# A change to a kernel

A Trainium2 kernel in Tile. Each change is traced through the code before it is run; then its result is given, and at the end why.

## The inputs

From the reference program:

~~~python
D_MODEL = 1024
BATCH = 1
SEQ = 2048
DEPTH = 1
GLA_HEADS = 4
GLA_DK = D_MODEL // 16
GLA_DV = D_MODEL // 8
GLA_WIDTH = GLA_HEADS * GLA_DV
GLA_GATE_RANK = 16
GLA_GATE_TAU = 16.0
GLA_CHUNK = 64
SWA_Q_HEADS = 8
SWA_KV_HEADS = 2
SWA_HEAD_DIM = D_MODEL // 16
SWA_WIDTH = SWA_Q_HEADS * SWA_HEAD_DIM
WINDOW = 128
SWA_BLOCK = 128
ROPE_THETA = 10000.0
RMS_EPS = 1e-6
D_MIX = GLA_WIDTH + SWA_WIDTH
COL_SIZES = (
    GLA_HEADS * GLA_DK,
    GLA_HEADS * GLA_DK,
    GLA_WIDTH,
    GLA_GATE_RANK,
    GLA_WIDTH,
    SWA_WIDTH,
    SWA_KV_HEADS * SWA_HEAD_DIM,
    SWA_KV_HEADS * SWA_HEAD_DIM,
    SWA_WIDTH,
)
D_IN = (4 * GLA_HEADS * GLA_DK // 2) + 2 * GLA_WIDTH + GLA_GATE_RANK + 2 * SWA_WIDTH + 2 * SWA_KV_HEADS * SWA_HEAD_DIM
kernel_name = "hymba_gla_swa_sink_adaln"
_drawn_inputs = setup_inputs
def setup_inputs(seed: int = 0) -> dict:
    key = jax.random.key(seed)
    ks = jax.random.split(key, 16)
    f32 = jnp.float32
    x = jax.random.normal(ks[0], (BATCH, SEQ, D_MODEL), f32)
    c = jax.random.normal(ks[1], (BATCH, D_MODEL), f32)
    offsets = jax.random.randint(ks[2], (BATCH, 1), 0, 4096, dtype=jnp.int32)
    positions = jnp.arange(SEQ, dtype=jnp.int32)[None, :] + offsets
    w_ada = jax.random.normal(ks[3], (DEPTH, D_MODEL, 3 * D_MODEL), f32) * (0.5 * D_MODEL ** -0.5)
    gate_bias = jnp.concatenate([jnp.zeros((2 * D_MODEL,), f32), jnp.ones((D_MODEL,), f32)])
    b_ada = gate_bias[None, :] + 0.02 * jax.random.normal(ks[4], (DEPTH, 3 * D_MODEL), f32)
    g_norm = 1.0 + 0.02 * jax.random.normal(ks[5], (DEPTH, D_MODEL), f32)
    w_in = jax.random.normal(ks[6], (DEPTH, D_MODEL, D_IN), f32) * (D_MODEL ** -0.5)
    w_decay = jax.random.normal(ks[7], (DEPTH, GLA_GATE_RANK, GLA_HEADS * GLA_DK), f32) * (GLA_GATE_RANK ** -0.5)
    b_decay = 0.1 * jax.random.normal(ks[8], (DEPTH, GLA_HEADS * GLA_DK), f32)
    g_gla_head = 1.0 + 0.02 * jax.random.normal(ks[9], (DEPTH, GLA_WIDTH), f32)
    sinks = 0.5 * jax.random.normal(ks[10], (DEPTH, SWA_Q_HEADS), f32)
    w_out = jax.random.normal(ks[11], (DEPTH, D_MIX, D_MODEL), f32) * (D_MIX ** -0.5)
    g_final = 1.0 + 0.02 * jax.random.normal(ks[12], (D_MODEL,), f32)
    return {"x": x, "c": c, "positions": positions, "w_ada": w_ada, "b_ada": b_ada,
            "g_norm": g_norm, "w_in": w_in, "w_decay": w_decay, "b_decay": b_decay,
            "g_gla_head": g_gla_head, "sinks": sinks, "w_out": w_out, "g_final": g_final}
def setup_inputs(seed=0):
    import zlib
    import numpy as np
    out = dict(_drawn_inputs(seed))
    spreads = {}
    factors = {'g_norm': 2.837, 'b_decay': 2.716, 'g_gla_head': 21.148, 'sinks': 64.0, 'g_final': 8.244}
    for name, (base, spread) in spreads.items():
        noise = np.random.default_rng([zlib.crc32(name.encode()), seed]).standard_normal(out[name].shape)
        drawn = base * np.exp(spread * noise) if base else spread * noise
        out[name] = __import__('jax').numpy.asarray(drawn.astype(out[name].dtype))
    for name, factor in factors.items():
        out[name] = (out[name] * factor).astype(out[name].dtype)
    return out
~~~

## The kernel

This version passes the check below. Parts that the changes do not touch are left out, as marked.

~~~python
from contextlib import ExitStack
import concourse.bass as bass
import concourse.tile as tile
from concourse import mybir
from concourse._compat import with_exitstack
from concourse.masks import make_identity
F32 = mybir.dt.float32
F32R = mybir.dt.float32r
I32 = mybir.dt.int32
AF = mybir.ActivationFunctionType
ALU = mybir.AluOpType
AX = mybir.AxisListType
PSUM = bass.MemoryType.PSUM
DRAM = bass.MemoryType.DRAM
P = 128
D = 1024
S = 2048
KT = D // P
HALF = 1024
NB = 512
TPH = HALF // P
EPS = 1e-6
TAU = 16.0
GQ, GK, GV, GA, GZ, SQ, SK, SV, SZ = 0, 256, 512, 1024, 1040, 1552, 2064, 2192, 2320
SLOTS = [
    ("qk0", ((GQ, 128), (GK, 128))),
    ("gz0", ((GZ, 256),)),
    ("gv0", ((GV, 256), (GA, 16))),
    ("qk1", ((GQ + 128, 128), (GK + 128, 128))),
    ("gz1", ((GZ + 256, 256),)),
    ("gv1", ((GV + 256, 256),)),
    ("kv", ((SK, 128), (SV, 128))),
    ("sz0", ((SZ, 256),)),
    ("sq0", ((SQ, 256),)),
    ("sq1", ((SQ + 256, 256),)),
    ("sz1", ((SZ + 256, 256),)),
]
SLOT_N = {n: sum(w for _, w in ps) for n, ps in SLOTS}
SLOT_O = {}
_o = 0
for _n, _ in SLOTS:
    SLOT_O[_n] = _o
# ... lines 43 to 48 stand in the diff
PI_C = (6.28125, 0.0019350051879882812, 3.019813448190689e-07, 1.0253376273028358e-11)
PI_F = (6.28125, 0.001934051513671875, 1.255422830581665e-06, 2.430840251310684e-10)
PI_MAX = 3.1415925
@with_exitstack
def layer_kernel(ctx, tc, x, xT, w_ada, w_gate, b_cols, b_gate, g_cols, c_cols, pos, inv_freq,
                 w_in, w_dec, g_head, sinks, w_out, g_fin, out):
    nc = tc.nc
    V, A, G, T, SY = nc.vector, nc.scalar, nc.gpsimd, nc.tensor, nc.sync
    def pool(name, bufs, space=None):
        kw = {} if space is None else {"space": space}
        return ctx.enter_context(tc.tile_pool(name=name, bufs=bufs, **kw))
    ctx2 = ExitStack()
# ... lines 61 to 67 stand in the diff
    mixd = dram.tile([P, 8, S], F32, name="mixd")
    def f(ap):
        return ap.bitcast(F32)
    def chain(prev, cur):
        if prev is not None:
            tc.add_manual_dep(
                cur.ins if hasattr(cur, "ins") else cur,
                (prev.ins if hasattr(prev, "ins") else prev).name,
                mybir.DependencyInfo(mybir.DependencyClass.NoSync, mybir.DependencyReason.DATA),
                reason="bank order",
            )
        return cur
    ident = const.tile([P, P], F32, name="ident")
    make_identity(nc, ident)
    ones = const.tile([P, P], F32, name="ones")
# ... lines 83 to 95 stand in the diff
    b_sb = const.tile([P, KT, 2], F32, name="b_sb")
    SY.dma_start(b_sb, b_cols)
    g_sb = const.tile([P, KT], F32, name="g_sb")
    SY.dma_start(g_sb, g_cols)
    def load_small():
        gh = const.tile([P, 4], F32, name="gh")
        A.dma_start(gh, g_head)
        sk = const.tile([P, 8], F32, name="sk")
# ... lines 104 to 111 stand in the diff
        sin = const.tile([P, 16, 32], F32, name="sin")
        pi_t = tmp.tile([P, 16], I32, name="pos_i", tag="posi", bufs=1)
        A.dma_start(pi_t, pos)
        fr = tmp.tile([P, 32], F32, name="fr", tag="fr", bufs=1)
        A.dma_start(fr, inv_freq.broadcast_to([P, 32]))
        pf = tmp.tile([P, 16], F32, name="pos_f", tag="posf", bufs=1)
        V.tensor_copy(pf, pi_t)
        n = tmp.tile([P, NB], F32, name="rn", tag="rn", bufs=1)
        r = tmp.tile([P, NB], F32, name="rr", tag="rr", bufs=1)
        l = sin.rearrange("p a b -> p (a b)")
        V.tensor_tensor(r.rearrange("p (a b) -> p a b", a=16),
                        pf.unsqueeze(2).broadcast_to([P, 16, 32]),
                        fr.unsqueeze(1).broadcast_to([P, 16, 32]), ALU.mult)
        V.tensor_scalar(n, r, INV_2PI / COARSE, MAGIC, op0=ALU.mult, op1=ALU.add)
        V.tensor_scalar(n, n, MAGIC, COARSE, op0=ALU.subtract, op1=ALU.mult)
        V.scalar_tensor_tensor(r, n, -PI_C[0], r, op0=ALU.mult, op1=ALU.add)
        V.scalar_tensor_tensor(r, n, -PI_C[1], r, op0=ALU.mult, op1=ALU.add)
        V.tensor_scalar(l, n, PI_C[2], None, op0=ALU.mult)
        V.scalar_tensor_tensor(l, n, PI_C[3], l, op0=ALU.mult, op1=ALU.add)
        V.tensor_scalar(n, r, INV_2PI, MAGIC, op0=ALU.mult, op1=ALU.add)
        V.tensor_scalar(n, n, MAGIC, None, op0=ALU.subtract)
        for p_ in PI_F:
            V.scalar_tensor_tensor(r, n, -p_, r, op0=ALU.mult, op1=ALU.add)
        V.tensor_tensor(r, r, l, ALU.subtract)
        V.tensor_scalar(n, r, INV_2PI, MAGIC, op0=ALU.mult, op1=ALU.add)
        V.tensor_scalar(n, n, MAGIC, None, op0=ALU.subtract)
        for p_ in PI_F:
            V.scalar_tensor_tensor(r, n, -p_, r, op0=ALU.mult, op1=ALU.add)
        V.tensor_scalar(r, r, PI_MAX, -PI_MAX, op0=ALU.min, op1=ALU.max)
# ... lines 141 to 143 left out
        last = A.activation(cf, r, AF.Sin, scale=0.5)
        V.tensor_tensor(cf, cf, cf, ALU.mult)
        V.tensor_scalar(cf, cf, -2.0, 1.0, op0=ALU.mult, op1=ALU.add)
        table = chain(last, A.preload_act_table_set("natural_log_exp_and_others"))
        chain(last0, table)
        return cos, sin, table
    begin = ctx2.enter_context(tc.tile_pool(name="begin2", bufs=1))
    cos, sin, table = rope_tables(begin)
    s_c = const.tile([P, KT], F32, name="s_c")
    chain(table, A.activation(s_c, c_sb, AF.Exp, scale=-1.0))
    V.tensor_scalar(s_c, s_c, 1.0, None, op0=ALU.add)
    V.reciprocal(s_c, s_c)
    V.tensor_tensor(s_c, s_c, c_sb, ALU.mult)
    amul = const.tile([P, KT], F32, name="amul")
    ashift = const.tile([P, KT], F32, name="ashift")
    def ada_cols(j):
        wa = begin.tile([P, KT, 2, P], F32, name=f"wa{j}", tag="wa", bufs=2)
        SY.dma_start(wa, w_ada[:, j])
        acc = begin.tile([P, 2, P], F32, name=f"acc{j}", tag="acc", bufs=2)
        V.tensor_scalar(acc, wa[:, 0], s_c[:, 0:1], None, op0=ALU.mult)
        for k in range(1, KT):
            V.scalar_tensor_tensor(acc, wa[:, k], s_c[:, k:k + 1], acc, op0=ALU.mult, op1=ALU.add)
        pm = att.tile([P, NB], F32, name=f"pm{j}", tag="att")
        for i in range(2):
            T.matmul(pm[:, i:i + 1], acc[:, i], ones[:, 0:1], start=True, stop=True)
        V.tensor_tensor(ashift[:, j:j + 1], pm[:, 0:1], b_sb[:, j, 0:1], ALU.add)
        t1 = begin.tile([P, 1], F32, name=f"adt{j}", tag="adt", bufs=2)
        V.tensor_tensor(t1, pm[:, 1:2], b_sb[:, j, 1:2], ALU.add)
        V.tensor_scalar(amul[:, j:j + 1], t1, 1.0, g_sb[:, j:j + 1], op0=ALU.add, op1=ALU.mult)
    def late_rows():
        acc = [keep.tile([P, NB], F32, name=f"gate{i}", tag="qk0", bufs=2) for i in range(2)]
        gfs = [keep.tile([P, NB], F32, name=f"gf{i}", tag="qk1", bufs=2) for i in range(2)]
# ... lines 176 to 197 stand in the diff
        o = SLOT_O[name]
# ... lines 199 to 208 stand in the diff
            V.tensor_tensor(lo[:, k:e, :n], r_, f(hi[:, k:e, :n]), ALU.subtract)
        if by_k:
            return hi, lo, part
        for k in range(0, KT, step):
            part(k)
        return hi, lo
    def mm3(ps, lh, ll, rh, rl, first, last):
        T.matmul(ps, lh, rh, start=first, stop=False)
        T.matmul(ps, lh, rl, start=False, stop=False)
        T.matmul(ps, ll, rh, start=False, stop=last)
    hh = [None] * KT
# ... lines 220 to 229 stand in the diff
            hh[j] = hp.tile([P, HALF], F32R, name=f"hh0_{j}", tag="hh")
            hl[j] = hp.tile([P, HALF], F32R, name=f"hl0_{j}", tag="hl")
            xt = begin.tile([P, HALF], F32, name=f"xt0_{j}", tag="xt0", bufs=KT)
            (SY if j % 2 == 0 else A).dma_start(xt, xT[j * P:(j + 1) * P, 0:HALF])
            xt0.append(xt)
            sq = begin.tile([P, HALF], F32, name=f"sq{j}", tag="sq", bufs=3)
            A.activation(sq, xt, AF.Square)
            for i in range(2):
                T.matmul(ps[i], ones, sq[:, i * NB:(i + 1) * NB], start=(j == 0), stop=(j == KT - 1))
        r = begin.tile([P, HALF], F32, name="rstd0", tag="rstd", bufs=1)
        for i in range(2):
            sl = slice(i * NB, (i + 1) * NB)
            A.activation(r[:, sl], ps[i], AF.Ln, bias=eps_c, scale=1.0 / D)
            A.activation(r[:, sl], r[:, sl], AF.Exp, scale=-0.5)
        rstd[0] = r
# ... lines 245 to 276 stand in the diff
        A.activation(e, e, AF.Ln, bias=1.0)
        V.scalar_tensor_tensor(e, z, 0.0, e, op0=ALU.min, op1=ALU.subtract)
    def gate_evac(ps, z, g=None):
        A.copy(z, ps)
        e = tmp.tile([P, NB], F32, name="ge", tag="ge", bufs=1)
        log_sigmoid(z, e)
        A.activation(e, e, AF.Exp)
        if g is None:
            G.tensor_tensor(z, z, e, ALU.mult)
        else:
            V.scalar_tensor_tensor(z, z, g, e, op0=ALU.mult, op1=ALU.mult)
    def rope(dst, src, nh, t):
        r2 = tmp.tile([P, nh, 64], F32, name="rope2", tag="rope2")
        V.tensor_tensor(dst.rearrange("p h (a b) -> p (h a) b", a=2),
                        src.rearrange("p h (a b) -> p (h a) b", a=2),
                        cos[:, t].unsqueeze(1).broadcast_to([P, 2 * nh, 32]), ALU.mult)
        V.scalar_tensor_tensor(r2[:, :, 0:32], src[:, :, 32:64], -1.0,
                               sin[:, t].unsqueeze(1).broadcast_to([P, nh, 32]), op0=ALU.mult, op1=ALU.mult)
        V.tensor_tensor(r2[:, :, 32:64], src[:, :, 0:32],
                        sin[:, t].unsqueeze(1).broadcast_to([P, nh, 32]), ALU.mult)
        G.tensor_tensor(dst, dst, r2, ALU.add)
    def proj_t(half, w, sink, outer=False):
        wh, wl = w[0], w[1]
        if outer:
            ps = {}
            for ct in range(2):
                for b in range(2):
                    ps[ct, b] = (mm if b == 0 else att).tile([P, NB], F32, name=f"pt{ct}{b}", tag="mm" if b == 0 else "att")
            for k in range(KT):
                outer(k)
                for ct in range(2):
                    for b in range(2):
                        cs = slice(ct * P, (ct + 1) * P)
                        bs = slice(b * NB, (b + 1) * NB)
                        mm3(ps[ct, b], wh[:, k, cs], wl[:, k, cs], hh[k][:, bs], hl[k][:, bs],
                            k == 0, k == KT - 1)
            for ct in range(2):
                for b in range(2):
                    sink(ct, b, ps[ct, b])
            return
        for b in range(2):
            for ct in range(2):
                cs = slice(ct * P, (ct + 1) * P)
                bs = slice(b * NB, (b + 1) * NB)
                p = mm.tile([P, NB], F32, name=f"pt{ct}{b}", tag="mm")
                for k in range(KT):
                    mm3(p, wh[:, k, cs], wl[:, k, cs], hh[k][:, bs], hl[k][:, bs], k == 0, k == KT - 1)
                sink(ct, b, p)
    def proj_n(half, w, n, sink):
        wh, wl = w
        for t in range(TPH):
            ts = slice(t * P, (t + 1) * P)
            p = mm.tile([P, NB], F32, name=f"pn{t}", tag="mm")
            for k in range(KT):
                mm3(p[:, :n], hh[k][:, ts], hl[k][:, ts], wh[:, k, :n], wl[:, k, :n], k == 0, k == KT - 1)
            sink(t, p)
    gat = {}
    qk = {}
    gzs = {}
# ... lines 336 to 348 stand in the diff
            A.activation(t, ps, AF.Copy, scale=0.125 if ct == 0 else 1.0)
            qk[pair, ct, b] = t
# ... lines 351 to 364 stand in the diff
                ga = tmp.tile([P, 32], F32, name="ga", tag="ga")
# ... lines 366 to 382 stand in the diff
            log_sigmoid(z, e)
            bc = tmp.tile([P, 4, P], F32, name="bc", tag="t_d")
            for i in range(4):
                V.tensor_tensor_scan(bc[:, i], ones, e[:, i * P:(i + 1) * P], 0.0, ALU.mult, ALU.add)
            ebm = tmp.tile([P, 4], F32, name="ebm", tag="ebm")
            A.activation(ebm, bc[:, :, 63], AF.Exp, scale=1.0 / TAU)
            d = tmp.tile([P, 4, P], F32, name="dd", tag="t_e", bufs=1)
            V.tensor_tensor(d, bc, bc[:, :, 63:64].broadcast_to([P, 4, P]), ALU.subtract)
            ep = tmp.tile([P, 4, P], F32, name="ep", tag="t_b")
            A.activation(ep, d, AF.Exp, scale=1.0 / TAU)
            en = tmp.tile([P, 4, P], F32, name="en", tag="t_f")
            A.activation(en, d, AF.Exp, scale=-1.0 / TAU)
            q3 = q.rearrange("p (a b) -> p a b", a=4)
            k3 = k.rearrange("p (a b) -> p a b", a=4)
            G.tensor_tensor(q3, q3, ep, ALU.mult)
            V.tensor_tensor(k3, k3, en, ALU.mult)
            elast = tmp.tile([P, 4], F32, name="elast", tag="elast", bufs=3)
            V.tensor_copy(elast, ep[:, :, 127])
            pk = att.tile([P, NB], F32, name="pk", tag="att")
            for i in range(4):
                T.transpose(pk[:, i * P:(i + 1) * P], k3[:, i], ident)
            kn = tmp.tile([P, 4, P], F32, name="kn", tag="t_c")
            A.copy(kn, pk.rearrange("p (a b) -> p a b", a=4))
            pc = [att.tile([P, 4, P], F32, name=f"pc{h}", tag="att") for h in range(2)]
            for i in range(4):
                for h in range(2):
                    hs = slice(h * 64, h * 64 + 64)
# ... lines 410 to 436 stand in the diff
                hs = slice(h * 64, h * 64 + 64)
                po = att.tile([P, NB], F32, name="po", tag="att")
                last = None
                for i in range(4):
                    v = gv[pair, 4 * b + i]
                    oc = slice(i * P, (i + 1) * P)
                    s_ = sT[h][:, i]
                    last = chain(last, T.matmul(po[:, oc], v[:, h * P:(h + 1) * P], s_, start=True,
                                                stop=rs[i] is None))
                    if rs[i] is not None:
                        last = chain(last, T.matmul(po[:, oc], rs[i][hs], q3[hs, i], start=False, stop=True))
                sq = tmp.tile([P, NB], F32, name="osq", tag="t_f")
                A.activation(sq, po, AF.Square)
                pm = att.tile([P, NB], F32, name="pms", tag="att")
                T.matmul(pm, ones, sq, start=True, stop=True)
# ... lines 452 to 458 stand in the diff
    kr = {}
    vs = {}
    szs = {}
    def sink_kv(half):
        def sink(t, ps):
            tt = half * TPH + t
# ... lines 465 to 471 stand in the diff
            vs[tt] = v
# ... lines 473 to 479 stand in the diff
    kst = []
    def make_kst():
        for i in range(2):
            kst.append(keep.tile([P, 5 * P], F32R, name=f"kst{i}"))
    def key_tile(kv, tt, slot):
        kh, kl = kst
        kd = tmp.tile([P, 2, 64], F32, name="kd", tag="kd")
        G.tensor_copy(kd, kr[tt][:, kv:kv + 1].broadcast_to([P, 2, 64]))
        pk = att.tile([P, NB], F32, name="pkt", tag="att")
        T.transpose(pk[:, 0:P], kd.rearrange("p a b -> p (a b)"), ident)
        ks = slice(slot * P, (slot + 1) * P)
        A.copy(kh[:, ks], pk[:, 0:P])
# ... lines 492 to 502 stand in the diff
        kh, kl = kst
        pq = att.tile([P, 2, P], F32, name="pq", tag="att")
        for pr in range(2):
            T.transpose(pq[:, pr], q[:, 2 * pr:2 * pr + 2].rearrange("p a b -> p (a b)"), ident)
        qs = tmp.tile([P, 4, P], F32R, name="qs", tag="t_f")
        lo, hi = slice(0, 64), slice(64, 128)
        for h, (a, b_) in enumerate(((lo, hi), (hi, lo))):
            A.copy(qs[a, h::2], pq[a])
            V.tensor_tensor(qs[b_, h::2], pq[a], f(qs[a, h::2]), ALU.subtract)
        s = tmp.tile([P, 4, P], F32, name="s", tag="t_a")
        j0 = (t % 4) * P if not first else P
        nj = 2 * P if not first else P
        for pr in range(2):
            ps = att.tile([P, 2, 2 * P], F32, name="psc", tag="att")
            last = None
            for h2 in range(2):
                h = 2 * pr + h2
                dst = ps[:, h2, 2 * P - nj:]
                last = chain(last, T.matmul(dst, qs[:, h], kh[:, j0:j0 + nj], start=True, stop=False))
                last = chain(last, T.matmul(dst, qs[:, h], kl[:, j0:j0 + nj], start=False, stop=True))
            sp = s[:, 2 * pr:2 * pr + 2]
            A.copy(sp, ps[:, :, P:])
            if first:
                G.affine_select(sp, sp, pattern=[[0, 2], [-1, P]], base=0, channel_multiplier=1,
                                compare_op=ALU.is_ge, fill=-3.0e38)
            else:
                V.copy_predicated(sp, m_ex.unsqueeze(1).broadcast_to([P, 2, P]), ps[:, :, :P])
        mx = tmp.tile([P, 4], F32, name="mx", tag="mx")
        V.tensor_reduce(mx, s, AX.X, ALU.max)
        hs = slice(4 * kv, 4 * kv + 4)
        nm = tmp.tile([P, 4], F32, name="nm", tag="nm")
        V.scalar_tensor_tensor(nm, mx, -0.125, nsk[:, hs], op0=ALU.mult, op1=ALU.min)
        es = tmp.tile([P, 4], F32, name="es", tag="es")
        V.tensor_tensor(es, sk[:, hs], nm, ALU.add)
        A.activation(es, es, AF.Exp)
        den = tmp.tile([P, 4], F32, name="den", tag="den")
        for h in range(4):
            A.activation(s[:, h], s[:, h], AF.Exp, bias=nm[:, h:h + 1], scale=0.125,
                         accum_out=den[:, h:h + 1])
        V.tensor_tensor(den, den, es, ALU.add)
        V.reciprocal(den, den)
        G.tensor_tensor(s, s, den.unsqueeze(2).broadcast_to([P, 4, P]), ALU.mult)
        pt = att.tile([P, 4, P], F32, name="ppt", tag="att")
        for h in range(4):
            T.transpose(pt[:, h], s[:, h], ident)
        parts = []
        h_ = tmp.tile([P, 4, P], F32R, name="ph", tag="t_b")
        A.copy(h_, pt)
        l_ = tmp.tile([P, 4, P], F32R, name="pl", tag="t_c")
        V.tensor_tensor(l_, pt, f(h_), ALU.subtract)
        for i, src in enumerate((h_, l_)):
            if not first:
                pv = tmp.tile([P, 4, P], F32R, name=f"pp{i}", tag="t_d" if i == 0 else "t_e", bufs=2 - i)
                G.affine_select(pv, f(src), pattern=[[0, 4], [-1, P]], base=-1, channel_multiplier=1,
                                compare_op=ALU.is_ge, fill=0.0)
                parts.append((tt - 1, pv))
                G.affine_select(src, f(src), pattern=[[0, 4], [1, P]], base=0, channel_multiplier=-1,
                                compare_op=ALU.is_ge, fill=0.0)
            parts.append((tt, src))
        po = att.tile([P, 4, P], F32, name="ppo", tag="att")
# ... lines 563 to 595 stand in the diff
        ts = slice(t * P, (t + 1) * P)
        raw = wp.tile([P, KT, P], F32, name=f"mr{t}", tag="wl")
        m2 = wp.tile([P, 2, KT, P], F32R, name=f"m2{t}", tag="wh")
        mh, ml = m2[:, 0], m2[:, 1]
# ... lines 600 to 625 stand in the diff
        norm0_k(k)
    held = []
    proj_t(0, w, lambda ct, b, ps: held.append((ct, b, ps)), outer=first_k)
# ... lines 629 to 659 stand in the diff
        out_tile(t)
_INS = ["x", "xT", "w_ada", "w_gate", "b_cols", "b_gate", "g_cols", "c_cols", "pos", "inv_freq",
        "w_in", "w_dec", "g_head", "sinks", "w_out", "g_fin"]
def kernel(**inputs):
    import numpy as np
    import concourse.bacc as bacc
    from concourse.bass_utils import run_bass_kernel_spmd
    a = {k: np.asarray(v) for k, v in inputs.items()}
    cont = np.ascontiguousarray
    x = cont(a["x"][0])
    wa = a["w_ada"][0]
    ba = a["b_ada"][0]
    w_in = a["w_in"][0]
    pieces = []
    for name, cols in SLOTS:
        w = np.concatenate([w_in[:, s:s + n] for s, n in cols], axis=1)
        pieces.append(w.reshape(KT, P, -1).transpose(1, 0, 2).reshape(P, -1))
    arrays = {
        "x": x,
        "xT": cont(x.T),
        "w_ada": cont(wa[:, :2 * D].reshape(KT, P, 2, KT, P).transpose(1, 3, 0, 2, 4)),
        "w_gate": cont(wa[:, 2 * D:].reshape(KT, P, D).transpose(1, 0, 2)),
        "b_cols": cont(ba[:2 * D].reshape(2, KT, P).transpose(2, 1, 0)),
        "b_gate": cont(ba[None, 2 * D:]),
        "g_cols": cont(a["g_norm"][0].reshape(KT, P).T),
        "c_cols": cont(a["c"][0].reshape(KT, P).T),
        "pos": cont(a["positions"][0].reshape(S // P, P).T),
        "inv_freq": (np.float32(1) / (10000.0 ** (np.arange(0, 64, 2) / 64)).astype(np.float32))[None, :],
        "w_in": cont(np.concatenate(pieces, axis=1)),
        "w_dec": cont(np.concatenate([a["w_decay"][0], a["b_decay"]], axis=0)),
        "g_head": cont(a["g_gla_head"][0].reshape(4, P).T),
        "sinks": cont(a["sinks"]),
        "w_out": cont(a["w_out"][0]),
# ... lines 693 to 696 left out
    for name in _INS:
        v = arrays[name]
        feed[f"in_{name}"] = v
        args.append(nc.dram_tensor(f"in_{name}", v.shape, mybir.dt.from_np(v.dtype), kind="ExternalInput").ap())
    args.append(nc.dram_tensor("out_0", (S, D), F32, kind="ExternalOutput").ap())
# ... lines 702 to 704 left out
    return r.results[0]["out_0"].reshape(1, S, D)
~~~

## The check

Each version is built for the chip and then run in the instruction-level simulator with its race detector on. The run must end, and the outputs must be finite and agree with the reference within bounds. A version can fail by a data race, a semaphore race, a deadlock, NaN or inf, wrong values, a read of memory that it has not written, or a refusal by the build. The simulator fills memory that was never written with NaN and refuses most reads of bytes that still belong to an earlier tile. Tile gives a tile its slot at its first write; tiles of one tag take their slots in the order in which the code first writes them, while other ready work may be reordered; a deadlock over slots is found when the kernel is built. The race detector takes semaphore waits and drains, with what follows from them, as order. Queue order serves between TensorE's matmuls and transposes, except in the row-tile case below; on another engine it does not order a compute instruction's write after an earlier compute instruction's read, whatever the distance. It also counts as data races, when nothing orders them, two engines on one PSUM bank and 32-partition quadrant, reads included; two matmuls from different row tiles of one tiling mode into one bank and quadrant; and two Pool instructions in which different Q7 cores both read or both write the same 16 partitions, the cores being counted from each operand's start partition. A wait on an engine's compute instruction covers its earlier compute instructions. Most reads of SBUF or PSUM bytes last written under another tensor's name are refused, padding included.

## Change 1, to the kernel above

~~~diff
--- before.py
+++ after.py
@@ -43,6 +43,7 @@
     _o += KT * SLOT_N[_n]
 W_COLS = _o
 MAXN = 272
+ZS, VB, QR = 5, 18, 6
 INV_2PI = 0.15915494309189535
 MAGIC = 12582912.0
 COARSE = 65536.0
@@ -61,7 +62,7 @@
     const = pool("const", 1)
     hp = pool("hp", 8)
     wp = pool("wp", 2)
-    stp = pool("stp", 3)
+    stp = pool("stp", 4)
     mm = pool("mm", 2, PSUM)
     att = pool("att", 6, PSUM)
     dram = pool("dram", 1, DRAM)
@@ -83,13 +84,9 @@
     G.memset(ones, 1.0)
     eps_c = const.tile([P, 1], F32, name="eps_c")
     G.memset(eps_c, EPS)
-    up_in = const.tile([P, P], F32, name="up_in")
-    G.affine_select(up_in, ones, pattern=[[1, P]], base=0, channel_multiplier=-1,
-                    compare_op=ALU.is_ge, fill=0.0)
     up_ex = const.tile([P, P], F32, name="up_ex")
     G.affine_select(up_ex, ones, pattern=[[1, P]], base=-1, channel_multiplier=-1,
                     compare_op=ALU.is_ge, fill=0.0)
-    m_in = up_in.bitcast(I32)
     m_ex = up_ex.bitcast(I32)
     c_sb = const.tile([P, KT], F32, name="c_sb")
     SY.dma_start(c_sb, c_cols)
@@ -104,8 +101,9 @@
         A.dma_start(sk, sinks.broadcast_to([P, 8]))
         nsk = const.tile([P, 8], F32, name="nsk")
         V.tensor_scalar(nsk, sk, -1.0, None, op0=ALU.mult)
-        wd = const.tile([17, 256], F32, name="wd")
-        A.dma_start(wd, w_dec)
+        wd = const.tile([64, 256], F32, name="wd")
+        for b in range(2):
+            A.dma_start(wd[32 * b:32 * b + 17], w_dec)
         return gh, sk, nsk, wd
     def rope_tables(tmp):
         cos = const.tile([P, 16, 32], F32, name="cos")
@@ -176,22 +174,21 @@
         for i in range(2):
             sl = slice(i * NB, (i + 1) * NB)
             A.dma_start(gfs[i], g_fin[:, sl].broadcast_to([P, NB]))
-        for k in range(KT):
-            wg = stp.tile([P, D], F32, name=f"wg{k}", tag="st")
-            A.dma_start(wg, w_gate[:, k])
-            for i in range(2):
-                sl = slice(i * NB, (i + 1) * NB)
+        for i in range(2):
+            sl = slice(i * NB, (i + 1) * NB)
+            for k in range(KT):
+                wg = stp.tile([P, NB], F32, name=f"wg{i}{k}", tag="st")
+                A.dma_start(wg, w_gate[:, k, sl])
                 if k == 0:
-                    V.tensor_scalar(acc[i], wg[:, sl], s_c[:, 0:1], None, op0=ALU.mult)
+                    V.tensor_scalar(acc[i], wg, s_c[:, 0:1], None, op0=ALU.mult)
                 else:
-                    V.scalar_tensor_tensor(acc[i], wg[:, sl], s_c[:, k:k + 1], acc[i],
+                    V.scalar_tensor_tensor(acc[i], wg, s_c[:, k:k + 1], acc[i],
                                            op0=ALU.mult, op1=ALU.add)
-        bg = stp.tile([P, D], F32, name="bg", tag="st")
-        A.dma_start(bg, b_gate.broadcast_to([P, D]))
-        for i in range(2):
+            bg = stp.tile([P, NB], F32, name=f"bg{i}", tag="st")
+            A.dma_start(bg, b_gate[:, sl].broadcast_to([P, NB]))
             pg = att.tile([P, NB], F32, name=f"pg{i}", tag="att")
             T.matmul(pg, ones, acc[i], start=True, stop=True)
-            V.tensor_tensor(acc[i], pg, bg[:, i * NB:(i + 1) * NB], ALU.add)
+            V.tensor_tensor(acc[i], pg, bg, ALU.add)
         return acc, gfs
     def load_w(half, name, by_k=False):
         n = SLOT_N[name]
@@ -199,10 +196,10 @@
         hi = wp.tile([P, KT, MAXN], F32R, name=f"wh_{name}{half}", tag="wh")
         lo = wp.tile([P, KT, MAXN], F32R, name=f"wl_{name}{half}", tag="wl")
         src = w_in[:, o:o + KT * n].rearrange("p (k n) -> p k n", n=n)
-        step = 1 if by_k else 3
+        step = 1 if by_k else 2
         def part(k):
             e = min(k + step, KT)
-            raw = stp.tile([P, 3, MAXN], F32, name=f"wr_{name}{half}{k}", tag="st")
+            raw = stp.tile([P, 2, MAXN], F32, name=f"wr_{name}{half}{k}", tag="st")
             r_ = raw[:, :e - k, :n]
             SY.dma_start(r_, src[:, k:e])
             A.copy(hi[:, k:e, :n], r_)
@@ -220,10 +217,18 @@
     hl = [None] * KT
     rstd = [None, None]
     xt0 = []
-    def h_split(half, j, xt):
+    def h_split(j, xt, sl):
         A.activation(xt, xt, AF.Identity, bias=ashift[:, j:j + 1], scale=amul[:, j:j + 1])
-        V.tensor_copy(hh[j], xt)
-        V.tensor_tensor(hl[j], xt, f(hh[j]), ALU.subtract)
+        V.tensor_copy(hh[j][:, sl], xt)
+        V.tensor_tensor(hl[j][:, sl], xt, f(hh[j][:, sl]), ALU.subtract)
+    def rsqrt(r, ms):
+        t = tmp.tile(list(r.shape), F32, name="nwt", tag=f"nwt{r.shape[1]}")
+        A.activation(r, ms, AF.Ln)
+        A.activation(r, r, AF.Exp, scale=-0.5)
+        V.tensor_tensor(t, r, r, ALU.mult)
+        V.tensor_tensor(t, t, ms, ALU.mult)
+        V.tensor_scalar(t, t, -0.5, 1.5, op0=ALU.mult, op1=ALU.add)
+        V.tensor_tensor(r, r, t, ALU.mult)
     def norm0_start():
         ps = [att.tile([P, NB], F32, name=f"ss{i}", tag="att") for i in range(2)]
         for j in range(KT):
@@ -245,32 +250,36 @@
     def norm0_k(j):
         xt = xt0[j]
         G.tensor_tensor(xt, xt, rstd[0], ALU.mult)
-        h_split(0, j, xt)
+        h_split(j, xt, slice(0, HALF))
     def norm1():
+        sq = tmp.tile([P, TPH, 2], F32, name="sq1", tag="sq1", bufs=1)
+        for t in range(TPH):
+            for i in range(2):
+                xn = stp.tile([P, NB], F32, name=f"xn{t}{i}", tag="st")
+                SY.dma_start(xn, x[HALF + t * P:HALF + (t + 1) * P, i * NB:(i + 1) * NB])
+                A.activation(xn, xn, AF.Square, accum_out=sq[:, t, i:i + 1])
         ss = tmp.tile([P, TPH], F32, name="ss1", tag="ss1", bufs=1)
-        for t in range(TPH):
-            xn = stp.tile([P, D], F32, name=f"xn{t}", tag="st")
-            SY.dma_start(xn, x[HALF + t * P:HALF + (t + 1) * P])
-            A.activation(xn, xn, AF.Square, accum_out=ss[:, t:t + 1])
-        A.activation(ss, ss, AF.Ln, bias=eps_c, scale=1.0 / D)
-        A.activation(ss, ss, AF.Exp, scale=-0.5)
-        r = [keep.tile([P, NB], F32, name=f"rstd1{i}", tag="qk0", bufs=2) for i in range(2)]
+        rr = tmp.tile([P, TPH], F32, name="rr1", tag="rr1", bufs=1)
+        V.tensor_tensor(ss, sq[:, :, 0], sq[:, :, 1], ALU.add)
+        V.tensor_scalar(ss, ss, 1.0 / D, EPS, op0=ALU.mult, op1=ALU.add)
+        rsqrt(rr, ss)
+        r = [keep.tile([P, NB], F32, name=f"rstd1{i}", tag="r1", bufs=2) for i in range(2)]
         for i in range(2):
             pr = att.tile([P, NB], F32, name=f"pr{i}", tag="att")
             for t in range(4):
-                dg = tmp.tile([P, P], F32, name=f"dg{i}{t}", tag="dg")
-                V.tensor_scalar(dg, ident, ss[:, 4 * i + t:4 * i + t + 1], None, op0=ALU.mult)
+                dg = tmp.tile([P, P], F32, name=f"dg{i}{t}", tag="dg", bufs=1)
+                V.tensor_scalar(dg, ident, rr[:, 4 * i + t:4 * i + t + 1], None, op0=ALU.mult)
                 T.matmul(pr[:, t * P:(t + 1) * P], ones, dg, start=True, stop=True)
             A.copy(r[i], pr)
         for j in range(KT):
-            xt = stp.tile([P, HALF], F32, name=f"xt1_{j}", tag="st")
-            SY.dma_start(xt, xT[j * P:(j + 1) * P, HALF:2 * HALF])
+            hh[j] = hp.tile([P, HALF], F32R, name=f"hh1_{j}", tag="hh")
+            hl[j] = hp.tile([P, HALF], F32R, name=f"hl1_{j}", tag="hl")
             for i in range(2):
                 sl = slice(i * NB, (i + 1) * NB)
-                G.tensor_tensor(xt[:, sl], xt[:, sl], r[i], ALU.mult)
-            hh[j] = hp.tile([P, HALF], F32R, name=f"hh1_{j}", tag="hh")
-            hl[j] = hp.tile([P, HALF], F32R, name=f"hl1_{j}", tag="hl")
-            h_split(1, j, xt)
+                xt = stp.tile([P, NB], F32, name=f"xt1_{j}{i}", tag="st")
+                SY.dma_start(xt, xT[j * P:(j + 1) * P, HALF + i * NB:HALF + (i + 1) * NB])
+                G.tensor_tensor(xt, xt, r[i], ALU.mult)
+                h_split(j, xt, sl)
     def log_sigmoid(z, e):
         V.scalar_tensor_tensor(e, z, -1.0, z, op0=ALU.mult, op1=ALU.min)
         A.activation(e, e, AF.Exp)
@@ -336,13 +345,6 @@
     gv = {}
     state = [None, None]
     e127 = [None, None]
-    sts = []
-    def zero_scores():
-        for i in range(3):
-            s_ = keep.tile([P, 4, P], F32, name=f"sT{i}")
-            G.memset(s_, 0.0)
-            sts.append(s_)
-    st_i = [0]
     def sink_qk(pair):
         def sink(ct, b, ps):
             t = keep.tile([P, NB], F32, name=f"qk{ct}", tag=f"qk{ct}", bufs=2)
@@ -351,14 +353,14 @@
         return sink
     def sink_gz(pair):
         def sink(ct, b, ps):
-            z = keep.tile([P, NB], F32, name="zs", tag="zs", bufs=4)
+            z = keep.tile([P, NB], F32, name="zs", tag="zs", bufs=ZS)
             h = 2 * pair + ct
             gate_evac(ps, z, gh[:, h:h + 1])
             gzs[pair, ct, b] = z
         return sink
     def sink_gv(pair):
         def sink(t, ps):
-            v = keep.tile([P, 256], F32, name="v", tag="v", bufs=10)
+            v = keep.tile([P, 256], F32, name="v", tag="v", bufs=VB)
             A.copy(v, ps[:, 0:256])
             gv[pair, t] = v
             if pair == 0:
@@ -366,17 +368,18 @@
                 G.memset(ga[:, 16:17], 1.0)
                 V.tensor_copy(ga[:, 0:16], ps[:, 256:272])
                 b, i = divmod(t, 4)
-                if i == 0:
-                    gat[b] = keep.tile([17, NB], F32, name=f"gat{b}", tag=f"gat{b}", bufs=1)
+                if t == 0:
+                    gat[0] = keep.tile([64, NB], F32, name="gat", tag="gat", bufs=1)
                 pt = att.tile([P, NB], F32, name="gaT", tag="att")
                 T.transpose(pt[0:17, 0:P], ga[:, 0:17], ident)
-                V.tensor_copy(gat[b][:, i * P:(i + 1) * P], pt[0:17, 0:P])
+                V.tensor_copy(gat[0][32 * b:32 * b + 17, i * P:(i + 1) * P], pt[0:17, 0:P])
         return sink
     def gla(half, pair):
         for b in range(2):
             q, k = qk[pair, 0, b], qk[pair, 1, b]
             pz = att.tile([P, NB], F32, name="pz", tag="att")
-            T.matmul(pz, wd[:, pair * P:(pair + 1) * P], gat[b], start=True, stop=True)
+            bs = slice(32 * b, 32 * b + 17)
+            T.matmul(pz, wd[bs, pair * P:(pair + 1) * P], gat[0][bs], start=True, stop=True)
             z = tmp.tile([P, NB], F32, name="dz", tag="t_d")
             A.copy(z, pz)
             e = tmp.tile([P, NB], F32, name="de", tag="t_a")
@@ -410,27 +413,29 @@
                     T.matmul(pc[h][:, i], k3[hs, i], q3[hs, i], start=True, stop=True)
             sT = []
             for h in range(2):
-                s_ = sts[st_i[0] % 3]
-                st_i[0] += 1
-                V.copy_predicated(s_, m_in.unsqueeze(1).broadcast_to([P, 4, P]), pc[h])
+                s_ = tmp.tile([P, 4, P], F32, name="sT", tag="t_d")
+                A.copy(s_, pc[h])
+                G.affine_select(s_, s_, pattern=[[0, 4], [1, P]], base=0, channel_multiplier=-1,
+                                compare_op=ALU.is_ge, fill=0.0)
                 sT.append(s_)
             rs = []
+            pu4 = att.tile([P, 4, P], F32, name="pu", tag="att")
             for i in range(4):
-                pu = att.tile([P, NB], F32, name="pu", tag="att")
+                pu = pu4[:, i]
                 v = gv[pair, 4 * b + i]
                 for h in range(2):
                     hs = slice(h * 64, h * 64 + 64)
-                    T.matmul(pu[hs, 0:P], kn[:, i, hs], v[:, h * P:(h + 1) * P], start=True, stop=True)
+                    T.matmul(pu[hs], kn[:, i, hs], v[:, h * P:(h + 1) * P], start=True, stop=True)
                 if state[pair] is None:
                     rs.append(None)
                     qn = keep.tile([P, P], F32, name=f"Q{pair}", tag=f"Q{pair}", bufs=2)
-                    V.tensor_copy(qn, pu[:, 0:P])
+                    V.tensor_copy(qn, pu)
                 else:
-                    r = keep.tile([P, P], F32, name=f"R{pair}", tag=f"R{pair}", bufs=4)
+                    r = keep.tile([P, P], F32, name=f"R{pair}", tag="R", bufs=5)
                     V.tensor_scalar(r, state[pair], e127[pair], ebm[:, i:i + 1], op0=ALU.mult, op1=ALU.mult)
                     rs.append(r)
                     qn = keep.tile([P, P], F32, name=f"Q{pair}", tag=f"Q{pair}", bufs=2)
-                    V.tensor_tensor(qn, r, pu[:, 0:P], ALU.add)
+                    V.tensor_tensor(qn, r, pu, ALU.add)
                 state[pair] = qn
                 e127[pair] = elast[:, i:i + 1]
             for h in range(2):
@@ -452,7 +457,7 @@
                 rt = tmp.tile([P, NB], F32, name="ort", tag="t_e", bufs=1)
                 A.activation(rt, pm, AF.Ln, bias=eps_c, scale=1.0 / 128)
                 A.activation(rt, rt, AF.Exp, scale=-0.5)
-                ms = tmp.tile([P, NB], F32, name="oms", tag="oms")
+                ms = tmp.tile([P, NB], F32, name="oms", tag="t_b")
                 V.tensor_tensor(ms, po, rt, ALU.mult)
                 G.tensor_tensor(ms, ms, gzs[pair, h, b], ALU.mult)
                 SY.dma_start(mixd[:, 2 * pair + h, half * HALF + b * NB:half * HALF + (b + 1) * NB], ms)
@@ -465,7 +470,7 @@
             kt = keep.tile([P, 2, 64], F32, name="kr", tag="kr", bufs=9)
             rope(kt, ps[:, 0:128].rearrange("p (h d) -> p h d", h=2), 2, tt)
             kr[tt] = kt
-            v = keep.tile([P, 2, 2, 64], F32R, name="vs", tag="v", bufs=10)
+            v = keep.tile([P, 2, 2, 64], F32R, name="vs", tag="v", bufs=VB)
             pv = ps[:, 128:256].rearrange("p (h d) -> p h d", h=2)
             A.copy(v[:, :, 0], pv)
             V.tensor_tensor(v[:, :, 1], pv, f(v[:, :, 0]), ALU.subtract)
@@ -473,7 +478,7 @@
         return sink
     def sink_sz(kv):
         def sink(ct, b, ps):
-            z = keep.tile([P, NB], F32, name="zs", tag="zs", bufs=4)
+            z = keep.tile([P, NB], F32, name="zs", tag="zs", bufs=ZS)
             gate_evac(ps, z)
             szs[kv, ct, b] = z
         return sink
@@ -492,11 +497,11 @@
         V.tensor_tensor(kl[:, ks], pk[:, 0:P], f(kh[:, ks]), ALU.subtract)
     def sink_sq(half, kv, qr_of):
         def sink(t, ps):
-            q = keep.tile([P, 4, 64], F32, name="qr", tag="qr", bufs=3)
+            q = keep.tile([P, 4, 64], F32, name="qr", tag="qr", bufs=QR)
             rope(q, ps[:, 0:256].rearrange("p (h d) -> p h d", h=4), 4, half * TPH + t)
             qr_of[t] = q
         return sink
-    def swa_tile(half, kv, t, q, ms):
+    def swa_tile(half, kv, t, q):
         tt = half * TPH + t
         first = tt == 0
         key_tile(kv, tt, t % 4 + 1)
@@ -563,33 +568,31 @@
         for i, (vt, src) in enumerate(parts):
             T.matmul(po, vs[vt][:, kv].rearrange("p a b -> p (a b)"), src, start=(i == 0),
                      stop=(i == len(parts) - 1))
-        o = tmp.tile([P, 2, P], F32, name="o", tag="o")
+        o = tmp.tile([P, 2, P], F32, name="o", tag="o", bufs=3)
         A.copy(o[lo], po[hi, 0::2])
         A.copy(o[hi], po[lo, 1::2])
         V.tensor_tensor(o[lo], po[lo, 0::2], o[lo], ALU.add)
         V.tensor_tensor(o[hi], po[hi, 1::2], o[hi], ALU.add)
         b, i = divmod(t, 4)
         for pr in range(2):
-            G.tensor_tensor(ms[pr][:, i * P:(i + 1) * P], o[:, pr],
-                            szs[kv, pr, b][:, i * P:(i + 1) * P], ALU.mult)
+            G.tensor_tensor(o[:, pr], o[:, pr], szs[kv, pr, b][:, i * P:(i + 1) * P], ALU.mult)
+        SY.dma_start(mixd[:, 4 + 2 * kv:6 + 2 * kv, tt * P:(tt + 1) * P], o)
     def swa(half, kv, qr_of):
-        for b in range(2):
-            if half + b > 0:
-                key_tile(kv, half * TPH + 4 * b - 1, 0)
-            ms = [tmp.tile([P, NB], F32, name=f"sms{pr}", tag="oms") for pr in range(2)]
-            for i in range(4):
-                swa_tile(half, kv, 4 * b + i, qr_of[4 * b + i], ms)
-            for pr in range(2):
-                SY.dma_start(mixd[:, 4 + 2 * kv + pr, half * HALF + b * NB:half * HALF + (b + 1) * NB], ms[pr])
+        for t in range(TPH):
+            if half + t > 0 and t % 4 == 0:
+                key_tile(kv, half * TPH + t - 1, 0)
+            swa_tile(half, kv, t, qr_of[t])
     woh, wol = [], []
     def load_wout():
         for k in range(KT):
             h_ = hp.tile([P, D], F32R, name=f"woh{k}", tag="hh")
             l_ = hp.tile([P, D], F32R, name=f"wol{k}", tag="hl")
-            raw = stp.tile([P, D], F32, name=f"wor{k}", tag="st")
-            SY.dma_start(raw, w_out[k * P:(k + 1) * P])
-            A.copy(h_, raw)
-            V.tensor_tensor(l_, raw, f(h_), ALU.subtract)
+            for n in range(2):
+                ns = slice(n * NB, (n + 1) * NB)
+                raw = stp.tile([P, NB], F32, name=f"wor{k}{n}", tag="st")
+                SY.dma_start(raw, w_out[k * P:(k + 1) * P, ns])
+                A.copy(h_[:, ns], raw)
+                V.tensor_tensor(l_[:, ns], raw, f(h_[:, ns]), ALU.subtract)
             woh.append(h_)
             wol.append(l_)
     def out_tile(t):
@@ -600,26 +603,32 @@
         SY.dma_start(raw, mixd[:, :, ts])
         A.copy(mh, raw)
         V.tensor_tensor(ml, raw, f(mh), ALU.subtract)
-        xt = stp.tile([P, D], F32, name=f"xr{t}", tag="st")
-        A.dma_start(xt, x[ts])
-        r = stp.tile([P, D], F32, name=f"r{t}", tag="st")
+        xt, r = [], []
+        sq = tmp.tile([P, 2], F32, name="fsq", tag="fsq")
+        for n in range(2):
+            ns = slice(n * NB, (n + 1) * NB)
+            xt.append(keep.tile([P, NB], F32, name=f"xr{t}{n}", tag="zs", bufs=ZS))
+            A.dma_start(xt[n], x[ts, ns])
+            r.append(tmp.tile([P, NB], F32, name=f"r{t}{n}", tag="t_a" if n == 0 else "t_b"))
         for n in range(2):
             ns = slice(n * NB, (n + 1) * NB)
             p = mm.tile([P, NB], F32, name=f"py{n}", tag="mm")
             for k in range(KT):
                 mm3(p, mh[:, k], ml[:, k], woh[k][:, ns], wol[k][:, ns], k == 0, k == KT - 1)
-            V.tensor_tensor(r[:, ns], p, gate[n], ALU.mult)
-            G.tensor_tensor(r[:, ns], r[:, ns], xt[:, ns], ALU.add)
-        ss = tmp.tile([P, 1], F32, name="fss", tag="fss")
-        A.activation(xt, r, AF.Square, accum_out=ss)
-        A.activation(ss, ss, AF.Ln, bias=eps_c, scale=1.0 / D)
-        A.activation(ss, ss, AF.Exp, scale=-0.5)
+            V.tensor_tensor(r[n], p, gate[n], ALU.mult)
+            G.tensor_tensor(r[n], r[n], xt[n], ALU.add)
+            A.activation(xt[n], r[n], AF.Square, accum_out=sq[:, n:n + 1])
+        ms = tmp.tile([P, 1], F32, name="fms", tag="fms")
+        rr = tmp.tile([P, 1], F32, name="frr", tag="frr")
+        V.tensor_tensor(ms, sq[:, 0:1], sq[:, 1:2], ALU.add)
+        V.tensor_scalar(ms, ms, 1.0 / D, EPS, op0=ALU.mult, op1=ALU.add)
+        rsqrt(rr, ms)
         for n in range(2):
             ns = slice(n * NB, (n + 1) * NB)
-            V.scalar_tensor_tensor(r[:, ns], r[:, ns], ss, gfin[n], op0=ALU.mult, op1=ALU.mult)
-        SY.dma_start(out[ts], r)
+            V.scalar_tensor_tensor(r[n], r[n], rr, gfin[n], op0=ALU.mult, op1=ALU.mult)
+            SY.dma_start(out[ts, ns], r[n])
     norm0_start()
-    w = load_w(0, "qk0", by_k=True)
+    w = load_w(0, "sz0", by_k=True)
     def first_k(k):
         ada_cols(k)
         w[2](k)
@@ -629,31 +638,30 @@
     ctx2.close()
     keep = pool("keep", 1)
     tmp = pool("tmp", 2)
-    zero_scores()
     make_kst()
     for h_ in held:
-        sink_qk(0)(*h_)
+        sink_sz(0)(*h_)
     gh, sk, nsk, wd = load_small()
     for half in range(2):
+        qr0, qr1 = {}, {}
+        proj_n(half, load_w(half, "kv"), 256, sink_kv(half))
+        proj_n(half, load_w(half, "sq0"), 256, sink_sq(half, 0, qr0))
         if half == 1:
-            norm1()
-            proj_t(half, load_w(half, "qk0"), sink_qk(0))
+            proj_t(half, load_w(half, "sz0"), sink_sz(0))
+        swa(half, 0, qr0)
         proj_n(half, load_w(half, "gv0"), 272, sink_gv(0))
+        proj_t(half, load_w(half, "qk0"), sink_qk(0))
         proj_t(half, load_w(half, "gz0"), sink_gz(0))
         gla(half, 0)
+        proj_n(half, load_w(half, "sq1"), 256, sink_sq(half, 1, qr1))
+        proj_t(half, load_w(half, "sz1"), sink_sz(1))
+        swa(half, 1, qr1)
+        proj_n(half, load_w(half, "gv1"), 256, sink_gv(1))
         proj_t(half, load_w(half, "qk1"), sink_qk(1))
-        proj_n(half, load_w(half, "gv1"), 256, sink_gv(1))
         proj_t(half, load_w(half, "gz1"), sink_gz(1))
+        if half == 0:
+            norm1()
         gla(half, 1)
-        proj_n(half, load_w(half, "kv"), 256, sink_kv(half))
-        qr = {}
-        proj_t(half, load_w(half, "sz0"), sink_sz(0))
-        proj_n(half, load_w(half, "sq0"), 256, sink_sq(half, 0, qr))
-        swa(half, 0, qr)
-        qr = {}
-        proj_n(half, load_w(half, "sq1"), 256, sink_sq(half, 1, qr))
-        proj_t(half, load_w(half, "sz1"), sink_sz(1))
-        swa(half, 1, qr)
     gate, gfin = late_rows()
     load_wout()
     for t in range(2 * TPH):
~~~

### Trace

1. The diff, in order.
 - New constants ZS=5, VB=18, QR=6. `stp` goes from 3 to 4 buffers.
 - `up_in`/`m_in` go. `wd` becomes [64,256], filled at partitions 0-16 and 32-48.
 - `late_rows`, `norm1`, `load_wout` use half-width "st" tiles, and `load_w` uses [P, 2, MAXN] in place of [P, 3, MAXN]. `h_split` takes a slice.
 - `rsqrt` is new, with tags nwt8 and nwt1. rstd1 moves to tag r1.
 - The `sts` ring goes. zs, v and qr get new depths. One `gat` [64,NB] replaces two.
 - `sT` moves to t_d with `affine_select`. `pu4` is one bank. R shares one tag of 5.
 - oms becomes t_b. `o` has 3 buffers and is gated in place and stored per tile.
 - `out_tile` uses zs, t_a, t_b. The phase order changes, and norm1 runs before `gla(0,1)`.

2. SBUF total per partition.
 - const: ident, ones, up_ex 1536; wd 1024; cos and sin 4096; small tiles about 352. Total about 7008.
 - hp: 8·(4096+4096) = 65536. wp: 4·8704 = 34816. stp: 4·2176 = 8704.
 - keep: qk 8192, zs 10240, v 18432, gat 2048, kst 5120, R 2560, Q 2048, kr 4608, qr 6144, r1 4096. Total 63488.
 - tmp: t_a, t_b, t_c, t_d, t_f 20480; t_e 2048; ge 2048; rope2 2048; ga 256; dg 512; o 3072; kd 1024; small ones about 864. Total about 32352.
 - The sum is about 211904. The Trainium skill's SBUF page leaves about 208 KiB = 212992, a margin near 1 KiB. The same sum for the passing code gives about 211550, so growth is some 350 bytes. It fits. The begin pool (about 70 KiB) stands over 116 KiB and closes before keep and tmp open.

3. Gate rows at partition 32. Transposed rows go by `V.tensor_copy(gat[0][32 * b:32 * b + 17, ...], pt[0:17, 0:P])`.
 - t=0 creates the tile (b=0, columns 0-127), t=4 writes partitions 32-48, t=7 writes columns 384-511. Each matmul reads exactly 17 rows by 512 columns, all written; `wd[bs]` has the same rows. Both operands start at 32, a legal row tile.
 - Could row tiles 0 and 32 meet in one bank? Each `pz` is its own att tile, and a reused bank waits for the reader of its former tenant, which itself followed that tenant's matmuls. Half 1 reallocates `gat` with one slot, after `gla(0,1)` has read it. Closed.

4. `sT`. `A.copy(s_, pc[h])` writes all 4·128 columns, then Pool selects in SBUF.
 - The keep condition is column − partition ≥ 0, the same as the former `up_in`. With partition = key and column = query, that is causal.
 - t_d order in one b is dz, bc, sT0, sT1 on two slots. dz ends in `log_sigmoid`; bc ends in ebm and d, before sT1's copy must start. The next dz waits for sT0's `po` matmuls. No cycle.
 - Masked values before selection are exponentials of decay differences divided by 16 from a centre point; over 128 steps these stay of order e^10, finite.

5. `pu4`. Matmuls for i=1 write the bank from which VectorE reads i=0.
 - That is one tensor and one bank, so the bank-level dependency puts each write after the earlier read.
 - Every matmul has start and stop set, in disjoint columns, so clearing the written-bits loses no partial sum; h selects different column quadrants under a full K=128. Closed.

6. R and elast.
 - b holds up to 4 R tiles; b=1 needs slots freed by b=0's `po`, which depend on nothing later. Pair 1 follows pair 0.
 - elast has 3 slots: while `gla(0,1)` writes its second, the kept pair 0 tile, its first and its second are live, exactly 3. At `gla(1,0)` the two kept tiles plus one new make 3. Holds.

7. v, kr, zs slots.
 - v: half 0 takes 8 vs and 8 gv0; gv1 takes 2 new and freed ones. At half 1, kv needs vs7 + 8, while gv1 of half 0 may hold 8: 17 of 18. Then gv0 with vs7 and 8 vs is also 17.
 - Would slot rotation collide with the long-lived vs7? Slots come from a free pool; under rotation over 10 slots the passing order would have collided too.
 - kr: kr7 + 8 = 9.
 - zs: 4 per phase, each set consumed by its swa or gla before the next four finish.

8. qr with 6 slots for 8 tiles, where in half 1 sz0 is projected after sq0.
 - The sinks for t=6 and 7 need qr0 and qr1 released. Those are last read by transposes into `pq` in `swa_tile`, which need kr, kst and att slots but not `szs`.
 - The gate waits for sz0, so o0 and o1 stay live; there are 3 o slots. After qr7 is written, the mm tiles free up, sz0 runs, and the gates proceed. Half 0's sq1/sz1 pair has the same form. No cycle.

9. swa. `half + t > 0 and t % 4 == 0` gives key_tile at half 0, t=4 (tile 3) and at half 1, t=0 (tile 7) and t=4 (tile 11), as before. `o` [P,2,P] matches `mixd[:, 4 + 2 * kv:6 + 2 * kv, ...]`. Pool multiplies in place from partition 0 in both operands, so its core mapping matches. The DMA follows both writes by tile dependency.

10. Moved norm1. It replaces `hh`/`hl` entries after every half 0 projection is traced; `gla(0,1)` uses neither. Each hh1_j gets both 512-column halves. `sq[:, t, i:i+1]` fills all 16 entries before the sum. `rsqrt` computes r·(1.5 − 0.5·r²·ms), a proper Newton step, with eps added once.

11. Start and tail.
 - The outer projection now loads sz0, and `sink_sz(0)(*h_)` evacuates the same four held banks (2 mm, 2 att) before later mm use; gate_evac without g needs no `gh`. Ordering against `load_small` is thus fine.
 - late_rows reads `w_gate[:, k, sl]` in matching halves.
 - out_tile: xr takes 2 of 5 zs slots, r tiles one each of t_a and t_b. fsq's two columns come from two accumulators before the add. Both halves of out are stored.

12. Forecast. No fault was reached. The riskiest new access is the half 1 qr write for t=6 with `szs` still pending; it closes because `T.transpose(pq[:, pr], q[...])` is the last reader of qr and needs no gate. Some doubt remains over the thin SBUF margin. A pass is expected.

Verdict before the run: it passes the check (chance of passing: 82 in 100).

### Result

The version passed the check.

## Why change 1 passed

A near version deadlocked:

~~~text
DeadlockException: Deadlock detected!
Tile kd_7020 (needed by I-7021, InstTensorCopy from kernel.py::492) is waiting for a slot of tag 'kd' (without tag= or offset=, a tile's tag is its name) of pool 'tmp' (bufs=2); all of that tag's slots are held by kd_6942, kd_6948.
Tile v_6006 (needed by I-6007, InstTensorCopy from kernel.py::364) is waiting for a slot of tag 'v' (without tag= or offset=, a tile's tag is its name) of pool 'keep' (bufs=16); all of that tag's slots are held by v_5774, v_5808, v_5841, v_5874, v_5907, v_5940, v_5973, vs_4482, vs_4516, vs_4550, vs_4584, vs_4618, vs_4652, vs_4686, vs_4720, vs_861.
[cut]
~~~

From that version to this one:

~~~diff
--- before.py
+++ after.py
@@ -44,5 +44,5 @@
 W_COLS = _o
 MAXN = 272
-ZS, VB, QR = 5, 16, 8
+ZS, VB, QR = 5, 18, 6
 INV_2PI = 0.15915494309189535
 MAGIC = 12582912.0
~~~

The easiest place to break is the `v` tag in half 1. The new order projects `kv` before `gv0`, and `swa(half, 1, qr1)` comes after `gla(half, 0)`. When `sink_gv(0)` writes its eighth tile, three groups are live:
- the eight `vs` tiles of half 1, which the second KV head still reads;
- the last `vs` tile of half 0, which `parts.append((tt - 1, pv))` needs at the first tile of `swa(1, 1, …)`;
- seven `v` tiles waiting for `gla(1, 0)`.

The eighth `v` tile makes 17. `VB = 18` on both `bufs=VB` lines holds them with one slot over.

The near version had `VB` at 16, and its message lists exactly 16 holders: seven `v_` tiles, eight `vs_4482` to `vs_4720`, and `vs_861`. `v_6006` waits. Its projection's PSUM tile cannot be released, the pass `swa(1, 1, …)` stalls too, and no `vs` slot comes free. `kd_7020` is likely a consequence, in `key_tile` of that later pass.

The deciding rule comes from the slot rule stated in the check and from the message: a tag's slots must cover the tiles live together at the next first write, where none of them can be released without that write. `QR` was 8 in the near version and is 6 here, so six `qr` slots suffice in this order. Whether `VB` at 17 builds was not run.

On a chip. No chip run of this version is shown, and a pass in the simulator leaves that open.

The trace in hindsight. The forecast was right. Step 7 decided it: "gv0 with vs7 and 8 vs is also 17" matches the near version's 16 holders plus the waiting `v_6006`. One unit in step 2 is wrong: the pools under the begin pool take 7008 + 65536 + 34816 + 8704 = 116064 bytes, about 113 KiB and not 116 KiB; nothing turns on it. The byte sum of step 2 recounts to 211904, against 211552 for the earlier kernel. Step 12 named the `qr` write as riskiest, yet the near run broke on `v`. Step 7 did not follow what a shortage would hold up. Its free-pool reading is supported by `vs_861` still being held beside much later tiles. The pass settles the doubts over the thin SBUF margin and over six `qr` slots. The size of the masked scores in step 4 was an estimate.

To carry over. When a reorder makes two kinds of tile share one tag across phases, count the tiles live at the last first write of each phase, including a tile carried from the previous half, and compare that with `bufs`.
